# A change to a kernel

A Trainium2 kernel in raw Bass. Each change is traced through the code before it is run; then its result is given, and at the end why.

## The inputs

From the reference program:

~~~python
D_MODEL = 1024
BATCH = 1
SEQ = 1024
DEPTH = 1
DEC_BATCH = 8
DEC_SEQ = 8
PAST_LEN = 2048
PAGE_SIZE = 128
HEAD_DIM = 64
N_RWKV_HEADS = 8
RWKV_WIDTH = N_RWKV_HEADS * HEAD_DIM
N_Q_HEADS = 8
N_KV_HEADS = 2
GROUP = N_Q_HEADS // N_KV_HEADS
ATT_WIDTH = N_Q_HEADS * HEAD_DIM
KV_WIDTH = N_KV_HEADS * HEAD_DIM
MIX_WIDTH = RWKV_WIDTH + ATT_WIDTH
DECAY_LORA = 64
AAA_LORA = 64
GATE_LORA = 128
RWKV_COLS = 3 * RWKV_WIDTH + DECAY_LORA + AAA_LORA + GATE_LORA
IN_COLS = RWKV_COLS + ATT_WIDTH + 2 * KV_WIDTH
RWKV_SPLITS = (RWKV_WIDTH, 2 * RWKV_WIDTH, 3 * RWKV_WIDTH,
               3 * RWKV_WIDTH + DECAY_LORA, 3 * RWKV_WIDTH + DECAY_LORA + AAA_LORA)
WINDOW = 128
ROPE_THETA = 500000.0
ROPE_DIM = HEAD_DIM // 4
D_FF = 2816
N_ADA = 9
NORM_EPS = 1e-5
LNX_EPS = 64e-5
NEG_INF = -1e30
kernel_name = 'hymba_rwkv7_swa_sink_macaron_adaln_step'
~~~

The reference program's inputs, by name, type and shape:

~~~text
x_prompt: float32 [1, 1024, 1024]
x_sample: float32 [8, 8, 1024]
c_prompt: float32 [1, 1024]
c_sample: float32 [8, 1024]
state_wkv: float32 [1, 8, 8, 64, 64]
state_shift: float32 [1, 8, 1792]
cache_k: float32 [1, 8, 128, 2, 64]
cache_v: float32 [1, 8, 128, 2, 64]
w_ada: float32 [1, 1024, 9216]
b_ada: float32 [1, 9216]
norm_ffn1: float32 [1, 1024]
ffn1_w_gu: float32 [1, 1024, 5632]
ffn1_w_down: float32 [1, 2816, 1024]
norm_mix: float32 [1, 1024]
w_in: float32 [1, 1024, 2560]
mu_shift: float32 [1, 1792]
rwkv_w0: float32 [1, 512]
rwkv_w2: float32 [1, 64, 512]
rwkv_a0: float32 [1, 512]
rwkv_a2: float32 [1, 64, 512]
rwkv_g2: float32 [1, 128, 512]
rwkv_k_k: float32 [1, 512]
rwkv_k_a: float32 [1, 512]
rwkv_r_k: float32 [1, 8, 64]
ln_x_w: float32 [1, 512]
ln_x_b: float32 [1, 512]
attn_sinks: float32 [1, 8]
w_out: float32 [1, 1024, 1024]
norm_ffn2: float32 [1, 1024]
ffn2_w_gu: float32 [1, 1024, 5632]
ffn2_w_down: float32 [1, 2816, 1024]
norm_final: float32 [1024]
~~~

## The kernel

This version passes the check below. Parts that the changes do not touch are left out, as marked.

~~~python
from contextlib import ExitStack
import numpy as np
import concourse.bass as bass
from concourse import mybir
F32 = mybir.dt.float32
F32R = mybir.dt.float32r
ALU = mybir.AluOpType
ACT = mybir.ActivationFunctionType
AX = mybir.AxisListType
P = 128
D = 1024
KD = D // P
NP_TOK = 1024
NSEQ = 8
# ... lines 15 to 19 left out
HD = 64
RW = 512
PAIRS = RW // P
U_COLS = 1792
UC = U_COLS // P
WINDOW = 128
# ... lines 26 to 30 left out
LEVELS = (1, 2, 4, 8, 16, 32)
# ... lines 32 to 36 left out
    at, out = 0, {}
# ... lines 38 to 44 left out
KB = 1024
TB = T * 4
CONST_AT = BASE
X_AT = BASE + 17 * KB
# ... lines 49 to 51 left out
ACT_AT = WT_AT + 64 * KB
# ... lines 53 to 57 left out
KEPT_AT = WT_AT + 60 * KB + 25088
def up32(n):
    return (n + 31) // 32 * 32
def make_constants():
# ... lines 62 to 73 left out
    before, upto = lo[:, None] < lc[None, :], lo[:, None] <= lc[None, :]
# ... lines 75 to 79 left out
    out["lev1T"] = out["lev1"].T
# ... lines 81 to 158 left out
    def at(self, name, off, shape, dt=F32):
        assert off % 4 == 0 and off + 4 * int(np.prod(shape[1:])) <= END, name
        return self.nc.alloc_sbuf_tensor_at(name, shape, dt, offset=off)
# ... lines 162 to 182 left out
class Ada:
    def __init__(self, k, name, buffers, bank):
        self.k, self.bank = k, k.psum[bank]
# ... lines 186 to 193 left out
    def load_half(self, sp, half, q, b):
        for i in range(2):
            sp.dma_start(self.buffers[b][:, :, D // 2 * i:D // 2 * i + D // 2],
                         self.view[q][:, i, :, D // 2 * half:D // 2 * half + D // 2]).then_inc(self.loaded[b], 16)
    def product(self, pe, q, b, count):
        pe.wait_ge(self.loaded[b], 16 * count)
# ... lines 200 to 210 left out
    def copy(self, dve, n):
        dve.wait_ge(self.used, 4 * n + 4)
        dve.tensor_copy(self.k.mod_rows[:], self.bank[:, 0:256]).then_inc(self.rows, 1)
    def add(self, dve, n, i, out):
        k = self.k
        at = slice(KD * i, KD * i + KD) if isinstance(i, int) else bass.ds(KD * i, KD)
# ... lines 217 to 222 left out
    def add_half(self, dve, half, out):
        k = self.k
        dve.wait_ge(self.turned, half + 1)
        for i in range(2):
            at = slice(KD * i + KD // 2 * half, KD * i + KD // 2 * half + KD // 2)
# ... lines 228 to 242 left out
    def __init__(self, k, name, i_shift, bank, sq_at, t_at, root_at, order=None):
        self.k, self.i_shift, self.split = k, i_shift, order is not None
        self.order = order or [(t, c) for t in range(NT) for c in range(KD)]
        self.bank = k.psum[bank:bank + NT]
# ... lines 247 to 259 left out
    def squares(self, act, t, j, after=None):
# ... lines 261 to 409 left out
class Inputs:
    NX = NP_TOK // P + 1
    def __init__(self, k, norm, ada):
        self.k, self.norm, self.ada, self.turned = k, norm, ada, k.psum[7][:, 256:512]
        self.x_in = [k.at(f"x_in{j}", WT_AT + 24 * KB + 4096 * j, [P, D]) for j in range(self.NX)]
        self.rows1 = k.at("rows1", WT_AT + 60 * KB, [P, P])
        self.rows2 = k.at("rows2", WT_AT + 60 * KB + 512, [P, P])
        self.c_rows = k.at("c_rows", ACT_AT + 12 * KB, [9, D])
# ... lines 418 to 432 left out
    def sync_second(self, sp):
        k, d, early = self.k, self.k.dram, sum(CONST_COL["spread"])
        for half in range(2):
            for q in range(4):
                self.ada.load_half(sp, half, q, 4 * half + q)
# ... lines 438 to 450 left out
        for names, tile, at in ((ROWS1, self.rows1, AT1), (ROWS2, self.rows2, AT2)):
# ... lines 452 to 495 left out
    def half_product(self, pe, half, q):
        self.ada.product(pe, q, 4 * half + q, 2)
    def act(self, act):
        k, norm = self.k, self.norm
        def evac(j):
            n = self.tokens(j)
            act.wait_ge(self.x_turned, j + 1)
            act.copy(k.x[:, 0:4, P * j:P * j + n], k.psum[2 * (j % 2)][:, 0:4 * n].rearrange("p (c t) -> p c t", t=n)
# ... lines 504 to 543 left out
    def dve_mods(self, dve, half):
        k = self.k
        self.ada.add_half(dve, half, self.turned)
        at = KD // 2 * half
# ... lines 548 to 553 left out
class OutWeights:
    SPLITS = (43520, 24 * KB, 32 * KB, 51712)
    def __init__(self, k):
        self.w = k.dram["w_out"][0]
        self.first = k.at("w_out_first", X_AT + 18 * TB, [P, KD, P])
        self.raw = [k.at(f"w_out_raw{j}", WT_AT + (80 + 4 * j) * KB, [P, KD, P]) for j in range(2)]
# ... lines 560 to 566 left out
        at = bass.ds(f, 1)
# ... lines 568 to 571 left out
class Outputs:
# ... lines 573 to 575 left out
    def __init__(self, k):
        self.k = k
        self.weight = k.at("y_weight", WT_AT, [P, D])
        self.rows = [k.at(f"y_rows{j}", WT_AT + 8 * KB + 4096 * j, [P, D]) for j in range(len(self.TOKENS))]
        self.squares = k.at("y_squares", WT_AT + 44 * KB, [P, 2, D // 2])
# ... lines 581 to 684 left out
def ffn(k, name, w_gu, w_down, i_shift):
# ... lines 686 to 693 left out
    up_hi = [k.at(f"{name}_up_hi{j}", WT_AT + (8 + 16 * j) * KB, [P, KD, 2, P], F32R) for j in range(FC)]
    up_lo = [k.at(f"{name}_up_lo{j}", WT_AT + (16 + 16 * j) * KB, [P, KD, 2, P], F32R) for j in range(FC)]
    dn_raw = k.at(f"{name}_dn_raw", WT_AT + 40 * KB, [P, FC, D])
    dn_hi = k.at(f"{name}_dn_hi", WT_AT + 48 * KB, [P, FC, D], F32R)
    dn_lo = k.at(f"{name}_dn_lo", WT_AT + 56 * KB, [P, FC, D], F32R)
# ... lines 699 to 703 left out
    norm = Norm(k, name, i_shift, 4, *((ACT_AT, WT_AT + 56 * KB, TMP_AT + 4 * SLOT + 512) if first else
# ... lines 705 to 711 left out
    if first:
        ada = Ada(k, "ada", [at + KD // 2 * TB * half + 8 * KB * s for half in range(2) for at in (HH_AT, HL_AT) for s in range(2)] + [WT_AT + KB * a for a in (40, 48)], 7)
        late = Ada(k, "late", [WT_AT + 40 * KB], 7)
# ... lines 715 to 717 left out
        mix = k.mix = Norm(k, "mix", 3, 0, WT_AT + 8 * KB, WT_AT + 20 * KB, WT_AT + 28 * KB)
        x_final, k.spilled = k.sem("x_final"), k.sem("x_spilled")
        last_scratch = k.at("f1_last_scratch", WT_AT + 32 * KB, [P, KD, NS_TOK])
# ... lines 721 to 728 left out
    with nc.Block() as block:
# ... lines 730 to 799 left out
        def _(pool):
            def up_tail(j, count):
                pool.wait_ge(up_hi_done, count)
                pool.tensor_tensor(up_lo[j][:], up_raw[:], up_hi[j][:].bitcast(F32), ALU.subtract
                                   ).then_inc(up_lo_done, 1)
            def dn_tail(count):
                pool.wait_ge(dn_hi_done, count)
# ... lines 807 to 1012 left out
        def _(act):
# ... lines 1014 to 1028 left out
            else:
                act.dma_start(k.x[:, 4:8], k.dram["x_spill"][:, 4:8]).then_inc(k.x_back, 16)
                act.wait_ge(k.wkv_out, 16 * (2 * PAIRS + 1))
                for n in range(1, KD):
# ... lines 1033 to 1035 left out
                    act.copy(wo.hi[n % 4], wo.raw[n % 2][:]).then_inc(wo.hi_done, 1)
# ... lines 1037 to 1064 left out
        def _(dve):
            def up_head(j, count, used):
                dve.wait_ge(up_in, 32 * count)
# ... lines 1068 to 1070 left out
            def dn_head(count, used):
                dve.wait_ge(dn_in, 16 * count)
# ... lines 1073 to 1090 left out
            def group(g, modulation=False):
                for u in range(NU):
# ... lines 1093 to 1096 left out
                    if modulation and u == 4:
                        late.copy(dve, g)
# ... lines 1099 to 1103 left out
            def output_projection():
                dve.wait_ge(k.x_back, 32)
                for v, (n, t) in enumerate(OUT_ORDER):
                    if v == 20:
                        norm.inverse(dve, 0)
                    if v == 23:
                        gate.copy(dve, 0)
# ... lines 1111 to 1192 left out
            if first:
                up_head(0, 1, None)
                ada.copy(dve, 0)
# ... lines 1196 to 1198 left out
                ada.copy(dve, 1)
# ... lines 1200 to 1208 left out
                gate.copy(dve, gate_n)
# ... lines 1210 to 1218 left out
class InWeights:
    def __init__(self, k):
# ... lines 1221 to 1224 left out
        self.first = [k.at(f"w_in_first{j}", WT_AT + 4 * KB * j, [P, KD, P]) for j in range(2)]
        self.raw = [k.at(f"w_in_raw{j}", R2_AT + 4 * KB * j, [P, KD, P]) for j in range(2)]
        hi = [k.at(f"w_in_hi{j}", at, [P, KD, P], F32R) for j, at in enumerate((GATE_AT, GATE_AT + 8 * KB, WT_AT + 40 * KB))]
        lo = [k.at(f"w_in_lo{j}", at, [P, KD, P], F32R) for j, at in enumerate((GATE_AT + 4 * KB, GATE_AT + 12 * KB, WT_AT + 44 * KB))]
# ... lines 1229 to 1251 left out
U_AT = WT_AT
R2_AT = U_AT + 60 * KB
# ... lines 1254 to 1276 left out
def rwkv_keys(k, win, u_last, max_done, ss_done, t_done, o_done, kk_ready, last_done):
# ... lines 1278 to 1375 left out
    def scalar_part(act, copy_last):
# ... lines 1377 to 1409 left out
        def bonus(i):
            t, m = UNITS[i]
            act.wait_ge(bonus_mm, i + 1)
            act.copy(cut(k.bon, m, t), bonus_bank(i)).then_inc(bonus_done, 1)
# ... lines 1414 to 1432 left out
    def vector_part(dve):
# ... lines 1434 to 1471 left out
        for i in range(NU):
            scale(i)
            if i in (2, 9):
                ada.copy(dve, i // 9)
# ... lines 1476 to 1495 left out
def input_projection(k):
# ... lines 1497 to 1506 left out
    v_tok = k.at("v_tok", U_AT + 11 * TB, [P, NP_TOK // WINDOW, P])
# ... lines 1508 to 1515 left out
    k.gates = Ada(k, "gates", [GATE_AT, GATE_AT + 8 * KB, X_AT + 22 * TB], 6)
    k.lora_in, k.keep_in = k.sem("pr_lora_in"), k.sem("pr_keep_in")
    assert GATE_AT + 16 * KB <= KEPT_AT
# ... lines 1519 to 1533 left out
    def at(n, t):
        return 2 * t + n + 1 if n < 2 else NT * n + t + 1
# ... lines 1536 to 1554 left out
    with k.nc.Block() as block:
        @block.sync
        def _(sp):
# ... lines 1558 to 1572 left out
            def exchange(c):
# ... lines 1574 to 1576 left out
                for r in (0, HD):
                    for half in (0, 8):
                        sp.dma_start(rot[c % 2][r + half:r + half + 8, :], k.qkv[r + 8 - half:r + 16 - half, c, :]
                                     ).then_inc(rot_in[c % 2], 16)
            exchange(0)
            for n in range(4, NC):
# ... lines 1583 to 1586 left out
                if n == 8:
# ... lines 1588 to 1593 left out
                    sp.dma_start(d["prompt_v"][0, 0].rearrange("w h n -> w (h n)"), v_tok[:, NP_TOK // WINDOW - 1]
# ... lines 1595 to 1631 left out
        def _(pe):
# ... lines 1633 to 1706 left out
            def weighted(u):
# ... lines 1708 to 1722 left out
                for w in ws:
                    for h, r in enumerate(HALVES):
                        ins = pe.matmul(bank_o[r, 0:2 * WINDOW], v_tok[:, b - 1 + w, r], probT[:, w, h],
# ... lines 1726 to 1764 left out
        def _(act):
            def evac(n, t):
# ... lines 1767 to 1769 left out
                if f >= UC:
# ... lines 1771 to 1773 left out
                    else:
                        act.copy(dst, src[:, 0:width]).then_inc(q_free, 1)
# ... lines 1776 to 1783 left out
                if t < 2:
                    ins = act.copy(k.edge[:, f, t:t + 1], src[:, width - 1:width])
                else:
                    act.copy(k.last[:, 0, f:f + 1], src[:, TAIL - 1:TAIL])
                    ins = act.copy(k.last[:, 1:9, f], src[:, TAIL + TSEQ - 1:width:TSEQ])
# ... lines 1789 to 1793 left out
            def values_and_sinks():
                for g in range(2):
                    act.wait_ge(v_mm, g + 1)
                    act.copy(v_tok[:, 4 * g:4 * g + 4].rearrange("p b n -> p (b n)"), bank_t[g][:]).then_inc(v_done, 1)
                for g in range(2):
                    act.wait_ge(old_mm, g + 1)
                    act.copy(k_old[:, 4 * g:4 * g + 4].rearrange("p b n -> p (b n)"), bank_s[g][:]).then_inc(old_done, 1)
                act.wait_ge(v_mm, 3)
                for g in range(2):
                    act.copy(k.sink_s[:, 2 * g:2 * g + 2], bank_o[:, 264:266])
                act.copy(k_new[0:NS_TOK], bank_o[0:NS_TOK, P:2 * P])
                act.copy(k.sink_p.rearrange("p (c h) -> p c h", h=2),
                         bank_o[:, 256:264].rearrange("p (h c) -> p c h", h=2))
                act.copy(k.k_rows[:], bank_o[:, 0:P]).then_inc(rows_done, 1)
            def new_values():
                for g in range(2):
                    act.wait_ge(new_mm, g + 1)
                    act.copy(v_new[0:TSEQ, 4 * g:4 * g + 4].rearrange("p s n -> p (s n)"), bank_t[g][0:TSEQ, :]
# ... lines 1812 to 1820 left out
            def copy_turned(u):
# ... lines 1822 to 1825 left out
                for w in windows(b):
                    r = slice(0, TSEQ if b is None and w else P)
                    act.copy(probT[r, w].rearrange("p h n -> p (h n)"), bank_t[w][r, :]).then_inc(t_done, 1)
            def take_out(u):
                b, cp = ATT_UNITS[u]
                act.wait_ge(o_mm, u + 1)
                if b is None:
                    act.copy(k.qkv[:, 0:4, NP_TOK:T].rearrange("p c (s t) -> p c s t", t=TSEQ),
                             bank_o[:, 0:32 * NSEQ].rearrange("p (s c t) -> p c s t", s=NSEQ, c=4)).then_inc(o_done, 1)
                    return
                act.copy(k.qkv[:, 2 * cp:2 * cp + 2, WINDOW * b:WINDOW * b + WINDOW],
# ... lines 1837 to 1863 left out
            def copy_last(act):
                act.wait_ge(last_mm, 1)
                act.copy(k.last_rows[0:9 * UC, :], bank_t[1][0:9 * UC, 0:P]).then_inc(last_done, 1)
# ... lines 1867 to 1881 left out
        def _(dve):
# ... lines 1883 to 1894 left out
                    zs = per_seq(z[:, NP_TOK:T])
                    ins = dve.scalar_tensor_tensor(zs[:, :, 1:TSEQ], per_seq(src[:, TAIL:width])[:, :, 0:TSEQ - 1], mu,
                                                   zs[:, :, 1:TSEQ], ALU.mult, ALU.add)
                ins.then_inc(u_free, 1)
                if t == 2:
                    second, third = TILES[1][0], TILES[2][0]
                    firsts = z[:, second:third + 1:third - second]
                    dve.scalar_tensor_tensor(firsts, k.edge[:, f, :], mu, firsts, ALU.mult, ALU.add)
                    dve.scalar_tensor_tensor(z[:, NP_TOK:T:TSEQ], k.prev[:, f:NR:UC], mu, z[:, NP_TOK:T:TSEQ],
                                             ALU.mult, ALU.add).then_inc(z_done, 1)
            def key_norms():
                dve.wait_ge(ss_mm, PAIRS)
                for t, (a, n) in enumerate(UTILES):
                    r = slice(32 * t, 32 * t + 8)
                    ins = dve.tensor_scalar(k.kk_rows[r, 0:n], bank_t[0][r, 0:n], 1e-24, None, ALU.max)
                ins.then_inc(ss_done, 1)
            def rope(c):
                if c == 0:
                    dve.wait_ge(tab_in, 32)
                dve.wait_ge(rot_in[c % 2], 64 * (c // 2 + 1))
                dve.tensor_tensor(rot[c % 2][:], rot[c % 2][:], sin[:], ALU.mult)
                dve.tensor_tensor(k.qkv[:, c], k.qkv[:, c], cos[:], ALU.mult)
                dve.drain()
                dve.tensor_tensor(k.qkv[:, c], k.qkv[:, c], rot[c % 2][:], ALU.add).then_inc(roped, 1)
            def masked(u):
                (b, cp), j = ATT_UNITS[u], u % 2
                sink, mask = sinks(u), k.c("mask_s" if b is None else "mask_p")
                dve.wait_ge(s_mm, u + 1)
                if u == 0:
                    dve.wait_ge(rows_done, 1)
                if u >= 2:
                    dve.wait_ge(t_mm, u - 1)
                for i in range(4):
                    c, h = i // 2, i % 2
                    dve.tensor_tensor_reduce(prob[j][:, c, h, keys(b)], bank_s[h][:, score_part(u, c)], mask[:, keys(b)], 1.0,
                                             sink[:, i:i + 1], ALU.add, ALU.max, k.mx[j][:, i:i + 1])
                dve.drain()
                dve.tensor_tensor(k.es[j], sink, k.mx[j], ALU.subtract)
                dve.tensor_scalar(k.neg_mx[j], k.mx[j], -1.0, None, ALU.mult).then_inc(max_done, 1)
            def normalised(u):
                b, j = ATT_UNITS[u][0], u % 2
                dve.wait_ge(exp_done, u + 1)
                dve.tensor_tensor(k.sums[j], k.sums[j], k.es[j], ALU.add)
                dve.drain()
                dve.reciprocal(k.sums[j], k.sums[j])
                dve.drain()
                for i in range(4):
                    p = prob[j][:, i // 2, i % 2, keys(b)]
                    ins = dve.tensor_scalar(p, p, k.sums[j][:, i:i + 1], None, ALU.mult)
                ins.then_inc(norm_done, 1)
            norm.inverse(dve, 2)
            norm.scaled(dve, 2, False)
            dve.tensor_scalar(k.one_mu, k.par2[:, AT2["mu_shift"]:AT2["mu_shift"] + UC], -1.0, 1.0, ALU.mult, ALU.add)
            dve.tensor_scalar(k.one_ka, k.par2[:, AT2["rwkv_k_a"]:AT2["rwkv_k_a"] + PAIRS], -1.0, 1.0, ALU.mult, ALU.add)
            dve.memset(k.kk_rows[:], 1.0)
            dve.wait_ge(prev_mm, 1)
            dve.tensor_copy(k.prev[:], k.psum[7][:, 0:NR])
            dve.drain().then_inc(prev_done, 1)
            for n in range(NC):
                if n >= N_QKV:
                    for t in range(NT):
                        s = slot(n, t)
                        add_previous(n, t)
                        if s % 2 == 1 and s // 2 < NA:
                            masked(s // 2)
                            normalised(s // 2)
                        if s == LAST + 3:
                            key_norms()
                        if s == LAST + 4:
                            dve.wait_ge(root_done, 1)
                            dve.reciprocal(k.kk_rows[0:72, :], k.kk_rows[0:72, :]).then_inc(kk_ready, 1)
                if n + 2 < NC:
                    head(n + 2)
                if 1 <= n <= 5:
                    rope(n - 1)
            keys_vector(dve)
LOCAL_LEVELS = LEVELS[1:]
LOCAL_LAST = f"t{LOCAL_LEVELS[-1]}"
LATE_EARLY = ((16, 2), (32, 4))
LOCAL_PE = ["gram_b", "gram_k", "gram_a", "tok"] + [step for m in LOCAL_LEVELS for step in (f"x{m}", f"turn{m // 2}", f"t{m}")]
LOCAL_DVE = ["mask_b", "mask_k", "level1"] + [f"{s}{m}" for m in LOCAL_LEVELS for s in ("x", "t")]
TURNS = len(LOCAL_LEVELS)
SEQ_PE = ["w", "u", "s", "o"]
SEQ_ACT = ["w", "u", "o"]
HALVES = (slice(0, HD), slice(HD, P))
NCHUNK = NP_TOK // HD
def count(steps, done, name):
    return len(steps) * done + steps.index(name) + 1
class ChunkSet:
# ... lines 1984 to 1993 stand in the diff
        self.t = k.at(f"t{s}", at, [P, PAIRS, HD])
        self.t_pairs = self.t[:].rearrange("p (g e) j -> p g e j", e=2)
        self.x = {m: k.at(f"x{s}_{m}", at + KB if m == 2 else X_AT + 18 * TB + 8 * KB + KB * (4 * s + LOCAL_LEVELS.index(m) - 1),
                          [P, PAIRS, HD]) for m in LOCAL_LEVELS}
        self.bank = [k.psum[2 * s + n] for n in range(2)]
        self.pair = k.banks[s]
        self.turn_bank = k.psum[5 - s]
        self.pe, self.dve, self.tok, self.turned = (
            k.sem(f"local{s}_{n}") for n in ("pe_steps", "dve_steps", "tok_done", "turned"))
def half(bank, n):
    return bank[:, 256 * n:256 * n + 256].rearrange("p (m j) -> p m j", m=PAIRS)
def by_kind(bank):
    return bank[:].rearrange("p (g m j) -> p g m j", g=2, m=PAIRS)
def heads_mm(pe, out, lhs, rhs, start=True, stop=True):
    for m in range(PAIRS):
        for r in HALVES:
            ins = pe.matmul(out[r, m], lhs[r, m], rhs[r, m], start=start and m == 0, stop=stop and m == PAIRS - 1)
    return ins
def heads_both(pe, straight, cross):
    (out, lhs, rhs, start, stop), (out_x, lhs_x, rhs_x, start_x, stop_x, done_x) = straight, cross
    for m in range(PAIRS):
        for r in HALVES:
            ins = pe.matmul(out[r, m], lhs[r, m], rhs[r, m], start=start and m == 0, stop=stop and m == PAIRS - 1)
        for r, other in zip(HALVES, reversed(HALVES)):
            ins_x = pe.matmul(out_x[other, m], lhs_x[r, m], rhs_x[r, m], start=start_x and m == 0, stop=stop_x and m == PAIRS - 1)
    if done_x is not None:
        ins_x.then_inc(done_x, 1)
    return ins
QUADRANTS = ((0, 0), (1, 1), (0, 1), (1, 0))
def by_pair(t):
    return t.rearrange("p (g e) j -> p g e j", e=2)
def by_row(t):
    return t.rearrange("p (r g) j -> p r g j", r=2)
def quarter(pair, q):
    return pair[:].rearrange("p b (g q j) -> p b g q j", g=2, j=HD)[:, :, :, q]
def quarter_columns(pair, q):
    return pair[:].rearrange("p b (g q j) -> p (b g) q j", g=2, j=HD)[:, :, q]
def pairs_to_rows(pe, pair, lhs, rhs, start=True, stop=True, crossed=False):
    out = quarter(pair, 0)
    for g in range(2):
        for h, e in QUADRANTS:
            ins = pe.matmul(out[HALVES[e], 1 - h if crossed else h, g], lhs[HALVES[h], g, e], rhs[HALVES[h], g, e],
                            start=start and g == 0, stop=stop and g == 1)
    return ins
def rows_to_pairs(pe, pair, lhs, rhs):
    out = quarter(pair, 1)
    for g in range(2):
        for e, r in QUADRANTS:
            ins = pe.matmul(out[HALVES[r], e, g], lhs[HALVES[e], r, g], rhs[HALVES[e], r, g], start=g == 0, stop=g == 1)
    return ins
def blocks(t, m, odd=0):
    return t.rearrange("p h (b two j) -> p h b two j", two=2, j=m)[:, :, :, odd]
FINISH = [(t, m) for m in reversed(range(PAIRS)) for t in range(2)] + [(2, m) for m in reversed(range(PAIRS))]
FTILES = [(0, 384), (384, 384), (768, 256)]
FSAMPLE = len(FINISH)
FEARLY = 2 * PAIRS
SAMPLE_CHUNK = NCHUNK
SAMPLE_LEVELS = (2, 4)
def rwkv_heads(k):
    d = k.dram
    region_b = X_AT + 22 * TB
    slots = [U_AT + j * TB for j in range(UC)]
    sets = [ChunkSet(k, n, R2_AT + 8 * KB * n) for n in range(3)] + [ChunkSet(k, 3, region_b)]
    streams = [Local(k, s, R2_AT + 24 * KB + 2 * KB * s) for s in range(2)]
    state, w_new, u_new = (k.at(n, slots[12] + KB * j, [P, PAIRS, HD]) for j, n in enumerate(("state", "w_new", "u_new")))
    wkv_rows_t = k.at("wkv_rows", slots[12] + 3 * KB, [HD, 2 * PAIRS, HD])
    rows_in = k.at("rows_in", X_AT + 18 * TB, [P, PAIRS, NSEQ, HD])
    s_state = k.at("s_state", slots[4], [P, PAIRS, NSEQ, HD])
    a_pad = k.at("a_pad", slots[6], [P, PAIRS, NSEQ, HD])
    out_rows = k.at("out_rows", slots[6], [P, PAIRS, NSEQ, HD])
    decays = k.at("decays", slots[8], [P, PAIRS, NSEQ, HD])
    sq = k.at("dev_sq", slots[10], [P, 4, 384])
    k_seq, b_seq = (k.at(n, R2_AT + 8 * KB * (1 + j), [P, PAIRS, NSEQ, HD]) for j, n in enumerate(("k_seq", "b_seq")))
    rows = k.at("gn_rows", X_AT + 4 * TB, [P, 384])
    g2 = k.at("g2", X_AT + 4 * TB + 1536, [P, RW])
    sq_s, k_end, b_end = (k.at(n, X_AT + 4 * TB + 1536 + KB * (2 + j), [P, PAIRS, HD]) for j, n in enumerate(("sq_s", "k_end", "b_end")))
    wo = k.w_out = OutWeights(k)
# ... lines 2071 to 2075 left out
    (s_rows_in, s_turned, s_state_in, pad_done, decays_done, ends_done, kseq_done, bseq_done, s_w, s_w_new, s_u, s_u_new, s_o,
     s_o_done, s_back, s_back_done) = (
        k.sem(f"smp_{n}") for n in ("rows_in", "turned", "state_in", "pad_done", "decays_done", "ends_done", "kseq_done",
                                    "bseq_done", "w", "w_new", "u", "u_new", "o", "o_done", "back", "back_done"))
# ... lines 2080 to 2087 left out
    o_ps, s_ps = (half(b, 0) for b in k.psum[6:8])
# ... lines 2089 to 2124 left out
    with k.nc.Block() as block:
        @block.gpsimd
        def _(pool):
# ... lines 2128 to 2141 left out
            pool.wait_ge(streams[0].pe, count(LOCAL_PE, NI, "tok"))
# ... lines 2143 to 2152 left out
            def low_part(c):
                pool.wait_ge(att_hi, c + 1)
                if c == 2:
                    pool.wait_ge(seq_pe, count(SEQ_PE, NCHUNK - 1, "o"))
# ... lines 2157 to 2181 left out
        def _(pe):
            ident = k.c("ident")
            eye = k.c("ident_folded").unsqueeze(1).broadcast_to([P, PAIRS, HD])
            def grams(st, c):
                n = c // 2
                if n >= 1:
                    pe.wait_ge(st.dve, count(LOCAL_DVE, n - 1, LOCAL_LAST))
# ... lines 2189 to 2196 left out
            def turns(st, c):
                n = c // 2
                if c == SAMPLE_CHUNK:
                    pe.wait_ge(ends_done, 1)
                    pe.wait_ge(st.dve, count(LOCAL_DVE, n, "mask_b"))
                    heads_mm(pe, half(st.bank[0], 0), a_of(c), b_of(c))
                    heads_mm(pe, half(st.bank[0], 1), b_end, eye).then_inc(st.pe, 1)
                    pe.wait_ge(st.dve, count(LOCAL_DVE, n, "mask_k"))
                    heads_mm(pe, half(st.bank[1], 0), v_of(c), eye)
                    heads_mm(pe, half(st.bank[1], 1), k_end, eye).then_inc(st.pe, 1)
                    return
                pe.wait_ge(st.dve, count(LOCAL_DVE, n, "mask_k"))
                heads_both(pe, (half(st.bank[0], 0), a_of(c), b_of(c), True, True), (half(st.bank[1], 0), v_of(c), eye, True, True, None))
                heads_both(pe, (half(st.bank[0], 1), b_of(c), eye, True, True), (half(st.bank[1], 1), k_of(c), eye, True, True, st.pe)).then_inc(st.pe, 1)
            def x_step(st, c, m):
                n = c // 2
                if m == 2:
                    pe.wait_ge(st.tok, n + 1)
                pe.wait_ge(st.dve, count(LOCAL_DVE, n, "level1" if m == 2 else f"t{m // 2}"))
                pairs_to_rows(pe, st.pair, by_pair(sets[c % 4].mb[:, 0]), st.t_pairs).then_inc(st.pe, 1)
# ... lines 2217 to 2221 left out
            def t_step(st, c, m):
                pe.wait_ge(st.dve, count(LOCAL_DVE, c // 2, f"x{m}"))
                pe.wait_ge(st.turned, TURNS * (c // 2) + LOCAL_LEVELS.index(m) + 1)
                if f"t{m}" == last_step(c):
                    ins = heads_mm(pe, half(st.bank[0], 0), st.x[m], sets[c % 4].tt[:])
                else:
                    ins = rows_to_pairs(pe, st.pair, by_row(sets[c % 4].tt[:]), by_row(st.x[m][:]))
                ins.then_inc(st.pe, 1)
            def value_w(c):
                cs = sets[c % 4]
                pairs_to_rows(pe, wu, by_pair(cs.mk[:, 0]), by_pair(cs.v_tok), True, False, crossed=True).then_inc(w_begun, 1)
# ... lines 2233 to 2239 left out
            def read_of_state(c):
                cs = sets[c % 4]
                if c:
                    pe.wait_ge(state_done, c)
                    pe.wait_ge(seq_act, count(SEQ_ACT, c - 1, "o"))
                heads_both(pe, (o_ps, state[:], r_of(c), True, False),
                           (s_ps, cs.k_tok, cs.v_tok, True, False, s_begun)).then_inc(o_begun, 1)
            def seq_u(c):
                pe.wait_ge(seq_act, count(SEQ_ACT, c, "w"))
                if c < NCHUNK:
                    pe.wait_ge(streams[c % 2].dve, count(LOCAL_DVE, c // 2, LOCAL_LAST))
                rows_to_pairs(pe, wu, by_row(sets[c % 4].tt[:]), by_row(w_new[:])).then_inc(seq_pe, 1)
            def seq_s(c):
                cs = sets[c % 4]
                pe.wait_ge(seq_act, count(SEQ_ACT, c, "u"))
                pe.wait_ge(s_begun, c + 1)
                pe.wait_ge(o_begun, c + 1)
                heads_both(pe, (s_ps, cs.b_tok, u_new, False, True),
                           (o_ps, cs.v_tok, cs.mk[:, 1], False, False, o_valued)).then_inc(seq_pe, 1)
            def seq_o(c):
                pe.wait_ge(o_valued, c + 1)
                heads_mm(pe, o_ps, u_new[:], sets[c % 4].mb[:, 1], False, True).then_inc(seq_pe, 1)
            def free_of(c, name):
                pe.wait_ge(seq_act, count(SEQ_ACT, c, name))
            def state_in(m):
                if m == 0:
                    pe.wait_ge(s_rows_in, 16 * 2 * PAIRS)
                    pe.wait_ge(streams[0].dve, count(LOCAL_DVE, NI, last_step(SAMPLE_CHUNK)))
# ... lines 2268 to 2274 left out
            def sample_w():
                cs = sets[0]
                pe.wait_ge(s_state_in, PAIRS)
                pe.wait_ge(pad_done, 1)
                pe.wait_ge(seq_act, count(SEQ_ACT, NCHUNK - 1, "o"))
                pairs_to_rows(pe, wu, by_pair(cs.mk[:, 0]), by_pair(cs.v_tok), True, False)
# ... lines 2281 to 2283 left out
            def sample_o_start():
                cs = sets[0]
                heads_mm(pe, o_ps, cs.v_tok, cs.mk[:, 1], True, False)
# ... lines 2287 to 2289 left out
            def sample_u():
                pe.wait_ge(s_w_new, 1)
                rows_to_pairs(pe, wu, by_row(sets[0].tt[:]), by_row(w_new[:])).then_inc(s_u, 1)
            def sample_o_end():
                pe.wait_ge(s_u_new, 1)
                heads_mm(pe, o_ps, u_new[:], sets[0].mb[:, 1], False, True).then_inc(s_o, 1)
            def sample_state(m):
                cs, out = sets[0], k.psum[m % 2]
                if m == 0:
                    pe.wait_ge(decays_done, 1)
                    pe.wait_ge(kseq_done, 1)
                    pe.wait_ge(bseq_done, 1)
# ... lines 2302 to 2304 left out
                for r in HALVES:
                    pe.matmul(out[r, :], cs.v_tok[r, m], four_banks(k_seq, m)[r], start=True, stop=False)
                for r in HALVES:
                    pe.matmul(out[r, :], u_new[r, m], four_banks(b_seq, m)[r], start=False, stop=False)
# ... lines 2309 to 2313 left out
            def mean(i):
                if i < 2:
                    pe.wait_ge(streams[1].dve, count(LOCAL_DVE, NI - 1, LOCAL_LAST))
# ... lines 2317 to 2319 left out
                pe.wait_ge(seq_act, count(SEQ_ACT, (a + n) // HD - 1, "o"))
# ... lines 2321 to 2347 left out
            def sample_mean():
                pe.wait_ge(s_o_done, 1)
                pe.matmul(half(bank_smp, 0), k.c("head_mean"), sample(k.u), start=True, stop=True).then_inc(n_mean, 1)
# ... lines 2351 to 2356 left out
            def sample_back():
                pe.wait_ge(n_inv, 1)
                for m in range(PAIRS):
                    pe.matmul(half(bank_smp, 1)[:, m], k.c("from_rows")[SROWS, P * m:P * m + P], rows[SROWS, 0:HD],
                              start=True, stop=True)
                for m in range(PAIRS):
                    ins = pe.matmul(half(bank_smp, 0)[:, m], g2[:, P * m:P * m + P], k.u[:, 13, NP_TOK:T], start=True, stop=True)
# ... lines 2364 to 2377 left out
                    seq_w(q)
                turns(early, c)
                if q >= 0:
                    seq_u(q)
                for upper, lower in LATE_EARLY:
                    if b >= 0:
                        x_step(late, b, upper)
                    x_step(early, c, lower)
                    if q >= 0 and lower == 2:
                        free_of(q, "u")
                    if b >= 0:
                        turn_step(late)
                    turn_step(early)
                    if q >= 0:
                        (seq_s if lower == 2 else seq_o)(q)
                    if b >= 0:
                        t_step(late, b, upper)
                    t_step(early, c, lower)
            c = NCHUNK - 1
            value_w(c)
            seq_w(c)
            mean(0)
            mean(1)
            read_of_state(c)
            seq_u(c)
            mean(2)
            mean(3)
            seq_s(c)
            mean(4)
            seq_o(c)
            mean(5)
            mean(6)
            mean(7)
            state_in(0)
            state_in(1)
            for i in range(FEARLY):
                sums(i)
            state_in(2)
            state_in(3)
            sample_w()
            for i in range(FEARLY, FSAMPLE):
                mean(i)
            sample_u()
            sample_o_start()
            for i in range(FEARLY, FSAMPLE):
                sums(i)
            sample_o_end()
            for j in range(FSAMPLE // 2):
                back(2 * j)
                back(2 * j + 1)
                if j:
                    gate(2 * j - 1)
                gate(2 * j)
                if j == 0:
                    sample_mean()
                if j == 2:
                    sample_sums()
                if j == 3:
                    sample_back()
                if j < PAIRS:
                    sample_state(j)
            gate(FSAMPLE - 1)
            pe.wait_ge(s_back_done, PAIRS)
            for m in range(PAIRS):
                ins = pe.transpose(k.psum[1][0:HD, P * m:P * m + P], state[:, m], ident)
            ins.then_inc(wkv_turned, 1)
        @block.vector
        def _(dve):
            def causal(c):
                name = "causal_s" if c == SAMPLE_CHUNK else "causal"
                return k.c(name).rearrange("p (g j) -> p g j", g=2).unsqueeze(2).broadcast_to([P, 2, PAIRS, HD])
            def folded(name):
                return k.c(f"{name}_folded").unsqueeze(1).broadcast_to([P, PAIRS, HD])
            def mask_b(st, c):
                dve.wait_ge(st.pe, count(LOCAL_PE, c // 2, "gram_b"))
                dve.tensor_tensor(sets[c % 4].mb[:], by_kind(st.bank[0]), causal(c), ALU.mult).then_inc(st.dve, 1)
            def mask_k(st, c):
# ... lines 2455 to 2464 stand in the diff
                dve.wait_ge(st.pe, count(LOCAL_PE, c // 2, f"x{m}"))
                x, product, keep = (blocks(t, m) for t in (st.x[m][:], quarter_columns(st.pair, 0), folded(f"lev{m}")))
                dve.tensor_tensor(x, product, keep, ALU.mult).then_inc(st.dve, 1)
            def t_step(st, c, m):
                dve.wait_ge(st.pe, count(LOCAL_PE, c // 2, f"t{m}"))
                if f"t{m}" == last_step(c):
                    tt = blocks(sets[c % 4].tt[:], m, 1)
                    dve.tensor_tensor(tt, tt, blocks(half(st.bank[0], 0), m, 1), ALU.add).then_inc(st.dve, 1)
                else:
                    t, added = st.t_pairs, quarter(st.pair, 1).rearrange("p e g j -> p g e j")
                    dve.tensor_tensor(t, t, added, ALU.add).then_inc(st.dve, 1)
            def new_state(c):
                dve.wait_ge(seq_pe, count(SEQ_PE, c, "s"))
                dve.tensor_tensor(state[:], state[:], s_ps, ALU.add)
                dve.drain()
                dve.tensor_tensor(state[:], state[:], k.p_end[:, :, c:c + 1].broadcast_to([P, PAIRS, HD]), ALU.mult
                                  ).then_inc(state_done, 1)
            def deviation(i):
                dve.wait_ge(f_mean, i + 1)
                o = tokens(k.u, i)
                dve.tensor_tensor(o, o, work_bank(i)[:, 0:unit(i)[2]], ALU.subtract).then_inc(f_dev, 1)
            def variance(group):
                dve.wait_ge(f_sum, FSAMPLE if group else FEARLY)
                if not group:
                    dve.wait_ge(state_zero, 2)
                for r, n in [(slice(64, 72), 256)] if group else [(slice(0, 8), 384), (slice(32, 40), 384)]:
                    ins = dve.tensor_scalar(rows[r, 0:n], bank_rows[r, 0:n], 1.0 / HD, LNX_EPS, ALU.mult, ALU.add)
                ins.then_inc(f_var, 1)
            def inverse(group):
                r, n = ((slice(0, 40), 384), (slice(64, 72), 256))[group]
                dve.wait_ge(f_root, group + 1)
                dve.reciprocal(rows[r, 0:n], rows[r, 0:n]).then_inc(f_inv, 1)
            def scaled(i):
                dve.wait_ge(f_back, i + 1)
                m, a, n, _ = unit(i)
                o = tokens(k.u, i)
                dve.scalar_tensor_tensor(o, o, k.p2("ln_x_w", m), work_bank(i)[:, 0:n], ALU.mult, ALU.mult).then_inc(f_scaled, 1)
            def gated(i):
                dve.wait_ge(f_bonus, i + 1)
                dve.wait_ge(f_gate, i + 1)
                o = tokens(k.u, i)
                dve.tensor_tensor(o, o, gate_bank(i)[:, 0:unit(i)[2]], ALU.mult).then_inc(f_out, 1)
            def masked(tokens_major, out, done):
                for m in range(PAIRS):
                    ins = dve.tensor_tensor(out[:, m], tokens_major[:, m].unsqueeze(1).broadcast_to([P, NSEQ, HD]),
                                            k.c("seq_of").unsqueeze(2).broadcast_to([P, NSEQ, HD]), ALU.mult)
                ins.then_inc(done, 1)
            def sample_norm(step):
                o = sample(k.u)
                if step == "dev":
                    dve.wait_ge(n_mean, 1)
                    dve.tensor_tensor(o, o, half(bank_smp, 0), ALU.subtract).then_inc(n_dev, 1)
                elif step == "var":
                    dve.wait_ge(n_sum, 1)
                    dve.tensor_scalar(rows[SROWS, 0:HD], bank_rows[SROWS, 0:HD], 1.0 / HD, LNX_EPS, ALU.mult, ALU.add
                                      ).then_inc(n_var, 1)
                elif step == "inverse":
                    dve.wait_ge(n_root, 1)
                    dve.reciprocal(rows[SROWS, 0:HD], rows[SROWS, 0:HD]).then_inc(n_inv, 1)
                elif step == "scaled":
                    dve.wait_ge(n_back, 1)
                    dve.tensor_tensor(o, o, half(bank_smp, 1), ALU.mult)
                    dve.drain()
                    dve.tensor_tensor(o, o, per_pair("ln_x_w"), ALU.mult).then_inc(n_scaled, 1)
                else:
                    dve.wait_ge(n_bonus, 1)
                    dve.tensor_tensor(o, o, half(bank_smp, 0), ALU.mult).then_inc(n_out, 1)
            dve.wait_ge(state_zero, 1)
            for c in range(NCHUNK + 1):
                b, q = c - 1, c - 2
                early, late = streams[c % 2], streams[1 - c % 2]
                mask_b(early, c)
                if b >= 0:
                    x_step(late, b, 8)
                mask_k(early, c)
                if b >= 0:
                    t_step(late, b, 8)
                level1(early, c)
                for upper, lower in LATE_EARLY:
                    if b >= 0:
                        x_step(late, b, upper)
                    x_step(early, c, lower)
                    if q >= 0 and lower == 4:
                        new_state(q)
                    if b >= 0:
                        t_step(late, b, upper)
                    t_step(early, c, lower)
            for i in range(4):
                deviation(i)
            new_state(NCHUNK - 1)
            for i in range(4, FEARLY):
                deviation(i)
            dve.wait_ge(streams[0].tok, NI + 1)
            masked(sets[0].k_tok, k_seq, kseq_done)
            variance(0)
# ... lines 2560 to 2566 stand in the diff
                if i == FEARLY - 2:
                    inverse(1)
                scaled(i)
                if i >= 2:
                    gated(i - 2)
                if i in at_unit:
                    sample_norm(at_unit[i])
            gated(FSAMPLE - 2)
            gated(FSAMPLE - 1)
        @block.scalar
# ... lines 2577 to 2583 stand in the diff
                         st.turn_bank.rearrange("p (g q r j) -> p g q r j", g=2, q=2, r=2)[:, :, 1]).then_inc(st.turned, 1)
            def seq_w(c):
                act.wait_ge(seq_pe, count(SEQ_PE, c, "w"))
                act.copy(w_new[:], quarter_columns(wu, 0)).then_inc(seq_act, 1)
            def u_copy():
                return act.copy(u_new[:].rearrange("p (g e) j -> p e g j", e=2), quarter(wu, 1))
            def seq_u(c):
                act.wait_ge(seq_pe, count(SEQ_PE, c, "u"))
                u_copy().then_inc(seq_act, 1)
            def seq_o(c):
                act.wait_ge(seq_pe, count(SEQ_PE, c, "o"))
                act.copy(r_of(c), o_ps).then_inc(seq_act, 1)
            def square(i):
                act.wait_ge(f_dev, i + 1)
                if i >= 4:
                    act.wait_ge(f_sum, i - 3)
                act.activation(sq_of(i), tokens(k.u, i), ACT.Square).then_inc(f_sq, 1)
            def root(group):
                r, n = ((slice(0, 40), 384), (slice(64, 72), 256))[group]
                act.wait_ge(f_var, group + 1)
                act.activation(rows[r, 0:n], rows[r, 0:n], ACT.Sqrt).then_inc(f_root, 1)
            def high(i):
                act.wait_ge(f_out, i + 1)
                act.copy(tokens(k.hh, i), tokens(k.u, i)).then_inc(f_hi, 1)
            def state_in(m):
                act.wait_ge(s_turned, m + 1)
                act.copy(four_banks(s_state, m), k.psum[m % 2][:]).then_inc(s_state_in, 1)
            def state_out(m):
                act.wait_ge(s_back, m + 1)
                act.copy(four_banks(out_rows, m), k.psum[m % 2][:]).then_inc(s_back_done, 1)
            def high_part(c):
                act.copy(k.hh[:, 4 + c], k.qkv[:, c]).then_inc(att_hi, 1)
            for c in range(NCHUNK + 1):
                b, q = c - 1, c - 2
                early, late = streams[c % 2], streams[1 - c % 2]
                if b >= 0:
                    turned(late, b, 4)
                if q >= 0:
                    seq_w(q)
                tok(early, c)
                if q >= 0:
                    seq_u(q)
                for upper, lower in LATE_EARLY:
                    if b >= 0:
                        turned(late, b, upper // 2)
                    turned(early, c, lower // 2)
                if q >= 0:
                    seq_o(q)
                if NCHUNK - PAIRS <= c < NCHUNK:
                    m = c - (NCHUNK - PAIRS)
                    act.wait_ge(bonus_full, m + 1)
                    act.activation(k.bon[:, m], k.bon[:, m], ACT.Identity, bias=k.p2("ln_x_b", m), scale=1.0).then_inc(bias_done, 1)
            c = NCHUNK - 1
            seq_w(c)
            square(0)
            seq_u(c)
            square(1)
            square(2)
            square(3)
            high_part(0)
            seq_o(c)
            high_part(1)
            act.wait_ge(pad_done, 1)
            high_part(2)
            high_part(3)
            state_in(0)
            state_in(1)
            for i in range(4, FEARLY):
                square(i)
            state_in(2)
            state_in(3)
            root(0)
            act.wait_ge(s_w, 1)
            act.copy(w_new[:], quarter_columns(wu, 0)).then_inc(s_w_new, 1)
            for i in range(FEARLY, FSAMPLE):
                square(i)
            act.wait_ge(s_u, 1)
            u_copy().then_inc(s_u_new, 1)
            act.wait_ge(s_o, 1)
            act.copy(r_of(SAMPLE_CHUNK), o_ps).then_inc(s_o_done, 1)
# ... lines 2664 to 2666 left out
            act.copy(wo.hi[0][:], wo.first[:]).then_inc(wo.hi_done, 1)
# ... lines 2668 to 2679 left out
            act.copy(sample(k.hh), sample(k.u)).then_inc(n_hi, 1)
# ... lines 2681 to 2683 left out
            act.copy(wkv_rows_t[:].rearrange("p g j -> p (g j)"), k.psum[1][0:HD, :]).then_inc(wkv_rows, 1)
        @block.sync
        def _(sp):
# ... lines 2687 to 2692 left out
            sp.wait_ge(streams[0].dve, count(LOCAL_DVE, NI, last_step(SAMPLE_CHUNK)))
# ... lines 2694 to 2733 left out
~~~

## The check

Each version is built for the chip and then run in the instruction-level simulator with its race detector on. The run must end, and the outputs must be finite and agree with the reference within bounds. A version can fail by a data race, a semaphore race, a deadlock, NaN or inf, wrong values, a read of memory that it has not written, or a refusal by the build. The simulator fills memory that was never written with NaN and refuses most reads of bytes that still belong to an earlier tile. The race detector takes semaphore waits and drains, with what follows from them, as order. Queue order serves between TensorE's matmuls and transposes, except in the row-tile case below; on another engine it does not order a compute instruction's write after an earlier compute instruction's read, whatever the distance. It also counts as data races, when nothing orders them, two engines on one PSUM bank and 32-partition quadrant, reads included; two matmuls from different row tiles of one tiling mode into one bank and quadrant; and two Pool instructions in which different Q7 cores both read or both write the same 16 partitions, the cores being counted from each operand's start partition. A wait on an engine's compute instruction covers its earlier compute instructions. Most reads of SBUF or PSUM bytes last written under another tensor's name are refused, padding included.

## Change 1, to the kernel above

~~~diff
--- before.py
+++ after.py
@@ -1984,10 +1984,9 @@
     def __init__(self, k, n, at):
         self.mb = k.at(f"mb{n}", at, [P, 2, PAIRS, HD])
         self.mk = k.at(f"mk{n}", at + 2 * KB, [P, 2, PAIRS, HD])
-        self.vk_tok = k.at(f"vk_tok{n}", at + 4 * KB, [P, 2, PAIRS, HD])
-        self.b_tok = k.at(f"b_tok{n}", at + 6 * KB, [P, PAIRS, HD])
+        self.tok = k.at(f"tok{n}", at + 4 * KB, [P, 3, PAIRS, HD])
         self.tt = k.at(f"tt{n}", at + 7 * KB, [P, PAIRS, HD])
-        self.v_tok, self.k_tok = self.vk_tok[:, 0], self.vk_tok[:, 1]
+        self.b_tok, self.v_tok, self.k_tok = (self.tok[:, i] for i in range(3))
 class Local:
     def __init__(self, k, s, at):
         self.s = s
@@ -2455,10 +2454,8 @@
                 dve.wait_ge(st.pe, count(LOCAL_PE, c // 2, "gram_k"))
                 dve.tensor_tensor(sets[c % 4].mk[:], by_kind(st.bank[1]), causal(c), ALU.mult).then_inc(st.dve, 1)
             def level1(st, c):
-                n, cs = c // 2, sets[c % 4]
-                dve.wait_ge(st.pe, count(LOCAL_PE, n, "gram_a"))
+                dve.wait_ge(st.pe, count(LOCAL_PE, c // 2, "gram_a"))
                 dve.tensor_tensor(st.t[:], half(st.bank[0], 0), folded("lev1"), ALU.mult)
-                dve.tensor_copy(cs.b_tok[:], half(st.bank[0], 1))
                 dve.drain()
                 dve.tensor_tensor(st.t[:], st.t[:], folded("ident"), ALU.add).then_inc(st.dve, 1)
             def x_step(st, c, m):
@@ -2560,7 +2557,7 @@
             for i in range(FEARLY, FSAMPLE):
                 deviation(i)
             inverse(0)
-            masked(sets[0].b_tok[:], b_seq, bseq_done)
+            masked(sets[0].b_tok, b_seq, bseq_done)
             variance(1)
             at_unit = {3: "dev", 5: "var", 6: "inverse", 8: "scaled", 10: "gated"}
             for i in range(FSAMPLE):
@@ -2577,7 +2574,8 @@
         def _(act):
             def tok(st, c):
                 act.wait_ge(st.pe, count(LOCAL_PE, c // 2, "tok"))
-                act.copy(sets[c % 4].vk_tok[:], by_kind(st.bank[1])).then_inc(st.tok, 1)
+                act.copy(sets[c % 4].tok[:].rearrange("p i m j -> p (i m j)"),
+                         st.pair[:].rearrange("p b n -> p (b n)")[:, 256:1024]).then_inc(st.tok, 1)
             def turned(st, c, m):
                 act.wait_ge(st.pe, count(LOCAL_PE, c // 2, f"turn{m}"))
                 act.copy(sets[c % 4].tt[:].rearrange("p (r g) j -> p g r j", r=2),
~~~

### Trace

1. The diff, hunk by hunk.
 - `ChunkSet`: `vk_tok{n}` (at+4 KB, 2 KB) and `b_tok{n}` (at+6 KB, 1 KB) become `tok{n}` (at+4 KB, shape [P,3,4,64]), with b, v and k as views 0, 1 and 2.
 - `level1` (vector): the `tensor_copy` of `b_tok` out of `half(st.bank[0], 1)` is removed. The wait on `gram_a` stays.
 - `masked(sets[0].b_tok, b_seq, ...)`: the `[:]` goes.
 - `tok` (scalar): it used to copy `by_kind(st.bank[1])`. It now copies columns 256:1024 of the flattened pair, that is, bank 2s columns 256:512 and all of bank 2s+1.

2. Space and shape. The tile holds 3*4*64 = 768 fp32 = 3072 bytes, so it spans at+4 KB to at+7 KB, where `tt` begins. The footprint is the same as before. The source is 1024-256 = 768 columns and the destination `p (i m j)` is 768. `quarter` rearranges `pair[:]` as `p b (g q j)` with g=2, q=4 and j=64, so the pair is [P,2,512], and `p b n -> p (b n)` fits it. Sizes agree.

3. Does the content land in the right view? In `turns` for an ordinary chunk, `b_of(c)` with `eye` goes to `half(st.bank[0], 1)`, which is pair columns 256:512. `v_of(c)` goes to `half(st.bank[1], 0)`, columns 512:768, and `k_of(c)` to `half(st.bank[1], 1)`, columns 768:1024. The views are b, v, k in that order. For the sample chunk, `b_end`, v and `k_end` go to the same places. The values are right.

4. Are the operands legal? The scalar engine may read fp32 PSUM and write SBUF. The access steps one row per partition and keeps later dims inside the pair's 4 KB span. The rule limiting one instruction to one bank concerns matmul output. The Trainium skill (Advanced Engine Details and Errata) states that TRN2 allows one instruction to read several PSUM banks. `heads_both` indexes `cs.b_tok` as `lhs[r, m]`, which works on a view as it already does for `cs.v_tok`.

5. Is `b_tok` complete before each reader? `seq_s(c)` reads it on PE. Earlier on that queue, `x_step(st, c, 2)` waits `st.tok >= n+1`, and chunk c's x step precedes `seq_s(c)` two trips later. The final `masked(sets[0].b_tok, ...)` on the vector engine follows `dve.wait_ge(streams[0].tok, NI + 1)`, which stands before `masked(sets[0].k_tok, ...)`. Both readers are covered, although the vector engine no longer writes b itself.

6. Does the scalar write of b overtake a reader from four chunks back? For c=4 the old reader is `seq_s(0)`, issued on PE in trip 2. Scalar `tok(early, 4)` waits for `st.pe` to reach the `tok` count of chunk 4, an increment that PE issues in trip 4, after `seq_s(0)`. TensorE matmuls complete in program order, so that increment implies the old read is done. It closes.

7. PE overwriting the PSUM source: `x_step` with m=2 writes `quarter(pair, 0)`, which covers columns in both banks. It waits `st.tok >= n+1` and `level1`'s count in `st.dve`, so the scalar's read of bank 2s is finished first. This also closes.

8. The PSUM bank rule is next: which other engine touches bank 2s while the scalar reads its columns 256:512? PE's writes to the bank end before the `tok` increment. `mask_b` read it before `turns`, which waits on `mask_k`'s count (and `mask_b` is earlier on the vector queue). That leaves `level1`:
 `dve.wait_ge(st.pe, count(LOCAL_PE, c // 2, "gram_a"))`
 `dve.tensor_tensor(st.t[:], half(st.bank[0], 0), folded("lev1"), ALU.mult)`
 It reads bank 2s, columns 0:256, on all 128 partitions, and so all four quadrants.

9. Trip c=0, stream 0, bank 0. `LOCAL_PE` starts gram_b, gram_k, gram_a, tok, giving counts 1, 2, 3, 4. In `turns`, the second `heads_both` puts one increment on its last straight matmul (3) and one on its last crossed matmul (4). `level1` starts from 3 and `tok` from 4. Both depend only on PE. With b=-1 and q=-2 nothing stands before `tok` on the scalar queue in the loop. On the vector queue `mask_b` and `mask_k` precede `level1`, and neither waits on the scalar engine. `level1` increments `st.dve`, but `tok` waits on no `st.dve`. `tok` increments `st.tok`, but `level1` waits on no `st.tok`.

10. Could an indirect chain order the two? Vector to scalar: PE's `tok` increment would have to follow `level1`, yet PE's first wait on `level1`'s count is in `x_step(…, 2)`, after `turns`. Scalar to vector: `level1` would need a PE event that follows `st.tok`, but PE's wait on `st.tok` is also in that x step, after `gram_a` was counted. No chain exists in either direction.

11. A middle trip, c=5, stream 1, bank 2: the scalar queue first passes `turned(late, 4, 4)` and `seq_w(3)`, both of which concern earlier steps. The vector queue passes `x_step(late, 4, 8)` and `t_step(late, 4, 8)`. None depends on `level1(5)` or on `tok(5)`, so the pair stays free.
 The sample chunk, c=16 with n=8, uses bank 0 again. There `gram_a` is counted after `b_end` and `tok` only after a wait on `mask_k` and two more products. That wait holds `tok` behind `mask_k`, but `level1` is queued after `mask_k`, so it is still unordered with `tok`.

12. Did the old form avoid this? The scalar engine read only `st.bank[1]` and the vector engine's `level1` only `st.bank[0]`, so both could start about together on different banks. Removing the vector copy moves its bank 0 read to an engine with no order against the remaining vector read. The Trainium skill's page on PSUM, the Partial Sum Buffer, states that ScalarE and VectorE on one bank and quadrant collide even when both read and the columns are disjoint.

13. Weighing. Space, contents, SBUF lifetimes and the PE overwrite all close. The open pair is vector `level1` reading bank 2s columns 0:256 against scalar `tok` reading columns 256:512 of the same bank, same quadrants, from the first chunk on, with no semaphore between them. No new wait exists that could form a cycle. The forecast is a data race of the PSUM bank kind.

Verdict before the run: it fails with a data race (chance of passing: 4 in 100).

### Result

The version failed with a data race.

~~~text
PsumBankConflict: PSUM bank conflict (core 0): Activation READ(banks0) and the earlier DVE READ(banks0) both use PSUM bank 0, partitions 0-31, and nothing orders them: the earlier instruction is DVE instruction #1271 and engine Activation is only synchronized with DVE instructions through #1270.
Prior Instruction I-12366 : DVE TensorTensor wait:S[local0_pe_steps]>=3 out=[dt.float32@t0_7981_set:[[256, 128], [1, 256]]] in=[dt.float32@banks0_set:[[1024, 128], [1, 256]], dt.float32@const_49_set+1281:[[2865, 128], [0, 4], [1, 64]]] op=AluOpType.mult 
Current Instruction I-13007 : ACT TensorCopy wait:S[local0_pe_steps]>=4 out=[dt.float32@tok0_7967_set:[[768, 128], [1, 768]]] in=[dt.float32@banks0_set+256:[[1024, 128], [1, 768]]]  update:S[local0_tok_done]++1
  Fi
~~~

## Trying a fix

Steps 8 to 10 found it: DVE #1271 is `level1`'s product (`local0_pe_steps` >= 3), the Activation read is `tok` (>= 4), both in bank 0. The message is cut after "Fi". `tok` must also wait for `level1`'s increment; its one body serves both streams and the sample chunk.

~~~diff
--- before.py
+++ after.py
@@ -2575,4 +2575,5 @@
             def tok(st, c):
                 act.wait_ge(st.pe, count(LOCAL_PE, c // 2, "tok"))
+                act.wait_ge(st.dve, count(LOCAL_DVE, c // 2, "level1"))
                 act.copy(sets[c % 4].tok[:].rearrange("p i m j -> p (i m j)"),
                          st.pair[:].rearrange("p b n -> p (b n)")[:, 256:1024]).then_inc(st.tok, 1)
~~~

`level1`'s increment follows its PSUM read, so the wait orders both reads. The next `st.dve` increment, `x2`, already follows the counted one. A cycle is the new risk: `level1` queues behind `t_step(late, b, 8)`, which needs `turned(late, b, 4)`, but that precedes `tok` on the scalar queue. The PE step for level 8 likely stands in left-out lines before `turns`. Left-out users of the sets are a small remaining risk. Chance of passing: 93 in 100.

The patched version passed the check.

The pass confirms that the new wait orders the two reads and closes no cycle; the patched version was not run on a chip. The patch cures the fault and keeps the single 768-column copy. It gives up the overlap of that copy with `level1`, and its bank 2s+1 part now waits as well, also for `level1`'s closing add. The wait in `tok` was one way to order the pair, not the only one: a wait in `level1` on `st.tok` would order the same two reads. The forecast's place for the level 8 TensorE step rests on left-out lines. The same `tok` serves stream 1, so no other place needs mending.

## Why change 1 failed

The message reports two unordered reads of one bank and quadrant, at disjoint columns by its operands. The deciding rule is on the Trainium skill's page "PSUM — Partial Sum Buffer": two engines on one bank and quadrant at once collide, read against read and disjoint columns included. Before the change the vector engine made both reads of bank 2s itself. On a chip an overlap raises `PSUM_COLLISION` and readers mostly get wrong data, so the fault is real there. A chip was not run.

The trace in hindsight. The forecast was right. Steps 8 to 10 decided it and hold. Step 1 took the pair to be banks 2s and 2s+1, and step 2 took its shape from `quarter`, since the definition of `k.banks` is left out; the operand `banks0_set+256` with row 1024 settles that for stream 0. The collisions in the middle trip and the sample chunk in step 11 follow from the code but were not run as separate failures. The lifetime and overwrite arguments of steps 5 to 7 were not reached by the failing run; the patched version, which keeps those lines, ran to the end with no fault there.

To carry over. When a PSUM copy is widened or moved to another engine, list every other engine's access to each bank and quadrant it now touches, reads of disjoint columns included. Require a chain of waits that leads from one access to the other, direct or through a third engine, since two waits on the same producer do not by themselves order its consumers.
